# A change to a kernel

A Trainium2 kernel in Tile. Each change is traced through the code before it is run; then its result is given, and at the end why.

## The inputs

From the reference program:

~~~python
D_MODEL = 1024
BATCH = 1
SEQ = 512
DEPTH = 2
EPS = 1e-6
D_FF = 4 * D_MODEL
CONV_CH = D_MODEL // 2
CONV_WIDTH = 31
ATTN_HEAD_DIM = 64
ATTN_HEADS = (D_MODEL // 2) // ATTN_HEAD_DIM
ATTN_WIDTH = ATTN_HEADS * ATTN_HEAD_DIM
MOBA_BLOCK = 256
MOBA_TOP_K = 3
MOBA_Q_CHUNK = 32
AB_IN_WIDTH = 2 * CONV_CH + 3 * ATTN_WIDTH
AB_OUT_WIDTH = CONV_CH + ATTN_WIDTH
LRU_WIDTH = D_MODEL
LRU_HEADS = 8
LRU_BLOCK = LRU_WIDTH // LRU_HEADS
LRU_CONV_WIDTH = 4
LRU_C = 8.0
N_EVEN = (DEPTH + 1) // 2
N_ODD = DEPTH // 2
CHUNK = 64
N_META = 16
ROPE_THETA = 10000.0
A_HEADS = 4
A_DK = 128
A_DV = 128
A_CONV = 4
B_HEADS = 4
B_DH = 128
IDX_HEADS = 8
IDX_DIM = 64
TOPK_MAX = 256
TOPK_DIV = 4
Q_BLOCK = 64
D_FF_2 = 2816
FFN_CONV = 3
A_WIDTH = A_HEADS * A_DV
B_WIDTH = B_HEADS * B_DH
IN_SPLITS = (A_HEADS * A_DK, A_HEADS * A_DK, A_WIDTH, A_WIDTH, A_HEADS, A_HEADS,
             B_WIDTH, B_DH, B_DH, IDX_HEADS * IDX_DIM, IDX_DIM, IDX_HEADS)
IN_COLS = sum(IN_SPLITS)
def setup_inputs(seed=0):
    out = dict(first_inputs(seed))
    for name, value in second_inputs(seed + 1).items():
        if name != "x":
            out[name + "_2"] = value
    return out
def setup_inputs(seed=0):
    import zlib
    import numpy as np
    out = dict(_drawn_inputs(seed))
    spreads = {}
    factors = {'ab_ln_g': 3.021,
     'ab_ln_b': 5.101,
     'c_b_r': 8.0,
     'c_b_i': 8.0,
     'a_out_norm_2': 5.944,
     'q_norm_2': 8.0,
     'k_norm_2': 8.0,
     'kidx_norm_2': 5.868,
     'norm_ffn_2': 2.877}
    for name, (base, spread) in spreads.items():
        noise = np.random.default_rng([zlib.crc32(name.encode()), seed]).standard_normal(out[name].shape)
        drawn = base * np.exp(spread * noise) if base else spread * noise
        out[name] = __import__('jax').numpy.asarray(drawn.astype(out[name].dtype))
    for name, factor in factors.items():
        out[name] = (out[name] * factor).astype(out[name].dtype)
    return out
~~~

## The kernel

This version passes the check below. Parts that the changes do not touch are left out, as marked.

~~~python
import math
from contextlib import ExitStack
import numpy as np
import concourse.bass as bass
import concourse.tile as tile
from concourse import mybir
F32 = mybir.dt.float32
F32R = mybir.dt.float32r
I32 = mybir.dt.int32
AF = mybir.ActivationFunctionType
ALU = mybir.AluOpType
AX = mybir.AxisListType
PSUM = bass.MemoryType.PSUM
P = 128
D = 1024
KB = D // P
S = 512
META = 16
T2 = S + META
EPS = 1e-6
NEG = -1.0e30
SQ2PI = math.sqrt(2.0 / math.pi)
class K:
    def __init__(self, ctx, tc, a):
        self.tc, self.nc, self.a = tc, tc.nc, a
        self.V, self.S, self.G, self.PE = tc.nc.vector, tc.nc.scalar, tc.nc.gpsimd, tc.nc.tensor
# ... lines 27 to 32 stand in the diff
        return f"{s}_{self.n}"
    def t(self, pool, shape, tag, dt=F32, bufs=None):
        kw = {} if bufs is None else {"bufs": bufs}
        return pool.tile(shape, dt, name=self.name(tag), tag=tag, **kw)
    def setup(self):
        nc, cp = self.nc, self.cp
        self.ident = cp.tile([P, P], F32, name="ident")
# ... lines 40 to 61 left out
    def cols(self, name, i, n):
        c, o = self.vec[name]
# ... lines 64 to 82 stand in the diff
        if T == S:
            if self.wide:
                ps = self.t(self.pp, [P, 2, 512], "mm", bufs=2)[:, 0, :]
            else:
                ps = self.t(self.pp, [P, 512], "mm", bufs=4)
            return ps, [(ps, 0, S)], ps
        ps = self.t(self.pp, [P, 2, 512], "mm", bufs=2)
        h = T2 // 2
# ... lines 91 to 112 stand in the diff
        else:
            self.S.copy(hi, x)
        (lo_engine or self.V).tensor_tensor(lo, x, hi.bitcast(F32), op=ALU.subtract)
    def norm_begin(self, T):
        self.xparts = [(self.t(self.xp, [P, T2], f"xh{k}", F32R)[:, :T],
                        self.t(self.xp, [P, T2], f"xl{k}", F32R)[:, :T]) for k in range(KB)]
# ... lines 119 to 121 left out
        hi, lo = self.xparts[kb]
        self.S.activation(hi, x, AF.Copy, scale=gain)
        self.V.scalar_tensor_tensor(lo, x, gain, hi.bitcast(F32), op0=ALU.mult, op1=ALU.subtract)
# ... lines 125 to 131 left out
        V = self.V
# ... lines 133 to 135 left out
        V.tensor_scalar(yi, xi, 1, None, op0=ALU.logical_shift_right)
        V.tensor_scalar(yi, yi, -1.0, float(0x5f3759df), op0=ALU.mult, op1=ALU.add)
        for _ in range(4):
# ... lines 139 to 147 left out
        ps = self.aux()
        for i, t0, n in self.tok_tiles(T):
# ... lines 150 to 157 left out
        dg = self.t(self.sp, [P, 4, P], "diag", bufs=1)
        self.V.tensor_tensor(dg, self.ident[:, None, :].to_broadcast([P, 4, P]),
                             r[:, :4, None].to_broadcast([P, 4, P]), op=ALU.mult)
        ps = self.aux()
        self.PE.matmul(ps, lhsT=self.ones, rhs=dg.rearrange("p a b -> p (a b)"), start=True, stop=True)
# ... lines 163 to 173 left out
        self.rT = self.rsqrt(c, list(c.shape), "rn")
        self.rbc = self.spread(self.rT, T, "rbc")
    def load_x(self, nxt):
# ... lines 177 to 179 left out
        with self.tc.tile_pool(name="xin", bufs=1) as xi:
# ... lines 181 to 190 left out
    def residual(self, nb, ps, T, half=False):
        x = self.x[nb][:, T2 - T:]
        self.V.scalar_tensor_tensor(self.v3(x, T), ps, 0.5 if half else 1.0, self.v3(x, T), op0=ALU.mult, op1=ALU.add)
    def mixer_ab(self, nxt):
# ... lines 195 to 201 stand in the diff
            self.nc.scalar.dma_start(tab, a["c_alibi"])
# ... lines 203 to 237 left out
            self.dense(w_in[:, 512:1024], self.xparts, S, ev_gate)
            qk = [self.t(mp, [P, S], f"qk{b}") for b in range(8)]
# ... lines 240 to 255 stand in the diff
                o = self.t(wk, [P, 512], "attno")
# ... lines 257 to 269 stand in the diff
                    V.reciprocal(m[:, 3:4], m[:, 2:3])
# ... lines 271 to 277 stand in the diff
                        PE.matmul(po[:, :64], lhsT=pts[:, P * j:P * j + P], rhs=vt[j][:, 64 * h:64 * h + 64],
                                  start=j == 0, stop=j == i)
                    S_.activation(o[:, 64 * h:64 * h + 64], po[:, :64], AF.Copy, scale=m[:, 3:4])
                pt = self.aux()
# ... lines 282 to 305 left out
            for b in range(4):
# ... lines 307 to 312 left out
                S_.activation(t, y, AF.Tanh)
# ... lines 314 to 346 stand in the diff
            V.tensor_tensor(r2, self.rbc, self.rbc, op=ALU.mult)
            parts = self.xparts
            for half in range(2):
                hid = [(self.t(hp, [P, S], f"hh{b}", F32R), self.t(hp, [P, S], f"hl{b}", F32R)) for b in range(16)]
# ... lines 351 to 358 left out
                def down(nb, ps):
                    t = self.t(wk, [P, S], "down")
                    V.tensor_tensor(t, ps, r2, op=ALU.mult)
# ... lines 362 to 374 stand in the diff
            wi = self.t(mp, [P, 8, P], "wi")
# ... lines 376 to 378 left out
            sp = self.softplus(mp, lam, -1.0, [P, 8])
# ... lines 380 to 417 left out
            def ev_g(b, ps):
                g = self.t(wk, [P, S], "gg")
                u = self.t(wk, [P, S], "gu")
                V.tensor_tensor(g, ps, self.rbc, op=ALU.mult)
                S_.activation(u, g, AF.Square)
                V.tensor_scalar(u, u, 0.044715 * SQ2PI, SQ2PI, op0=ALU.mult, op1=ALU.add)
                G.tensor_tensor(u, u, g, op=ALU.mult)
                S_.activation(u, u, AF.Tanh)
                V.scalar_tensor_tensor(g, u, 1.0, g, op0=ALU.add, op1=ALU.mult)
                V.scalar_tensor_tensor(g, g, 0.5, h[b], op0=ALU.mult, op1=ALU.mult)
                yp[b] = (self.t(mp, [P, S], f"wt{b}", F32R), self.t(mp, [P, S], f"yl{b}", F32R))
                self.split(g, *yp[b])
# ... lines 430 to 437 left out
        V, S_ = self.V, self.S
# ... lines 439 to 444 left out
        V.tensor_tensor(e, e, x, op=ALU.min)
        S_.activation(e, e, AF.Exp)
        V.tensor_scalar(u, e, 1.0, None, op0=ALU.add)
        S_.activation(l, u, AF.Ln)
        V.tensor_scalar(d, u, 1.0, None, op0=ALU.subtract)
        V.tensor_scalar(r, d, 0.0, None, op0=ALU.is_equal)
        V.tensor_tensor(l, l, r, op=ALU.add)
        V.tensor_tensor(d, d, r, op=ALU.add)
        V.reciprocal(d, d)
        V.tensor_tensor(l, l, d, op=ALU.mult)
        V.tensor_tensor(l, l, e, op=ALU.mult)
        V.tensor_scalar(r, x, sign, 0.0, op0=ALU.mult, op1=ALU.max)
        V.tensor_tensor(r, r, l, op=ALU.add)
        return r
    def load_meta(self):
        with self.tc.tile_pool(name="meta", bufs=1) as mp:
# ... lines 461 to 471 left out
        self.sacc1 = self.t(self.xp, [P, T2], "sacc1")[:, :S]
    def turn_block(self, kb):
        S_, V, G = self.S, self.V, self.G
        x, m = self.x[kb][:, META:], self.x[kb][:, :META]
        hi, lo = self.xparts[kb]
        gain, fin, gg = self.col("norm_mix", kb), self.col("final_norm", kb), self.gg[:, kb:kb + 1]
        S_.activation(hi[:, META:], x, AF.Copy, scale=gg)
        V.scalar_tensor_tensor(lo[:, META:], x, gg, hi[:, META:].bitcast(F32), op0=ALU.mult, op1=ALU.subtract)
# ... lines 480 to 486 stand in the diff
        if kb:
            G.tensor_tensor(self.sacc, self.sacc, sq, op=ALU.add)
            G.tensor_tensor(self.sacc1, self.sacc1, s1, op=ALU.add)
    def turn_end(self):
        V = self.V
# ... lines 492 to 494 left out
        V.tensor_tensor(q, r1, r1, op=ALU.mult)
        V.tensor_tensor(c[:, :4], c[:, :4], q, op=ALU.mult)
        V.tensor_scalar(c, c, EPS, None, op0=ALU.add)
        rT = self.rsqrt(c, [P, 5], "rn")
        V.tensor_tensor(rT[:, :4], rT[:, :4], r1, op=ALU.mult)
        self.rT = rT
        self.rbc = self.spread(rT, T2, "rbc")
        f = self.spread(r1, S, "sacc1")
        for k in range(KB):
            x = self.x[k][:, META:]
# ... lines 505 to 515 stand in the diff
        a, V, S_, G, PE, nc = self.a, self.V, self.S, self.G, self.PE, self.nc
        w_in = a["w_in_2"][l]
        H4 = range(4)
        tiles = [(4, 0, META)] + [(i, META + P * i, P) for i in range(4)]
# ... lines 520 to 526 stand in the diff
            es1 = ExitStack()
# ... lines 528 to 533 stand in the diff
                nc.scalar.dma_start(tabI[i], a["c_ropeI"][i])
                nc.scalar.dma_start(tabA[i], a["c_ropeA"][i])
            tabT = self.t(ip, [P, 2, 5, 32], "tabT")
            nc.scalar.dma_start(tabT, a["c_ropeT"])
# ... lines 538 to 546 stand in the diff
            nc.sync.dma_start(r3(raw)[:, :, 8:80], wv[:, :, 3336:3408])
            S_.copy(hi[:, :640], raw[:, :640])
            V.tensor_tensor(lo[:, :640], raw[:, :640], hi[:, :640].bitcast(F32), op=ALU.subtract)
            view, halves, ps = self.mm(T2)
            for k in range(KB):
                xh, xl = self.xparts[k]
# ... lines 553 to 612 left out
            def ev_qk(name, h, out):
                def ev(b, ps):
                    hh = h + b
                    p5 = self.aux()
                    squares(ps, 0, p5)
                    V.tensor_copy(sq5[:, hh, :4], p5[:, :4])
                    V.tensor_copy(sq5[:META, hh, 4:5], p5[:META, 4:5])
                    raw = self.t(wk, [P, 3 + T2], "ax")[:, :T2]
                    S_.activation(self.v3(raw, T2), ps, AF.Copy, scale=self.col(name, l))
                    self.rope(raw, tabA, self.rotA, out[b], wk)
                return ev
            def ev_v(b, ps):
                raw = self.t(wk, [P, 3 + T2], "ax")[:, :T2]
                S_.copy(self.v3(raw, T2), ps)
                for i, t0, n in tiles:
# ... lines 628 to 637 stand in the diff
            qsc = self.t(sm, [P, 5, 5], "qsc")
            V.tensor_tensor(qsc, f5, rT[:, None, :].to_broadcast([P, 5, 5]), op=ALU.mult)
            kbc = self.spread(qsc[:, 4, :], T2, "sacc")
            V.tensor_tensor(kT, kT, kbc, op=ALU.mult)
            qn = self.t(sm, [P, 5, 4], "qn")
# ... lines 643 to 649 stand in the diff
                for h in range(8):
# ... lines 651 to 656 left out
                    if h == 0:
                        V.tensor_scalar(sc, t[:, :W], iw[:, i, h:h + 1], None, op0=ALU.mult)
# ... lines 659 to 664 stand in the diff
            G.memset(cs5, 4.0)
            def ev_a(b, ps):
# ... lines 667 to 685 left out
            def ev_z(b, ps):
                z = self.t(wk, [P, T2], "ac")
                t = self.t(wk, [P, T2], "sqq")
# ... lines 689 to 707 stand in the diff
                    V.max(m8, src)
                    if it < 15:
                        V.match_replace(out=w, in_to_replace=m8, in_values=src, imm_value=-3.0e38)
# ... lines 711 to 770 stand in the diff
            T = lambda n: self.t(sm, T54, n)
# ... lines 772 to 810 left out
# ... lines 811 to 817 stand in the diff
                return x[:n, :4 * n].rearrange("p (h c) -> p h c", h=4)
            def h128(x, n):
                return x[:n].rearrange("p (h c) -> p h c", h=4)
# ... lines 821 to 839 stand in the diff
                for h in H4:
                    PE.matmul(hn(pg, n)[:, h, :], lhsT=self.ones[:n, :n], rhs=dg[:n, h, :n], start=True, stop=True)
                dec = d("dec")
                for h in H4:
                    V.scalar_tensor_tensor(dec[:n, h, :n], hn(pg, n)[:, h, :], gc[:n, i, h:h + 1], self.mneg[:n, :n],
                                           op0=ALU.subtract, op1=ALU.add)
                S_.activation(dec[:n, :, :n], dec[:n, :, :n], AF.Exp)
# ... lines 847 to 853 stand in the diff
                pkk = self.aux()
                for h in H4:
                    PE.matmul(hn(pkk, n)[:, h, :], lhsT=k2[h][:, t0:t0 + n], rhs=k2[h][:, t0:t0 + n], start=True, stop=True)
                mt = dec
# ... lines 858 to 863 stand in the diff
                    PE.matmul(hn(pb, n)[:, h, :], lhsT=self.ones[:n, :n], rhs=db[:n, h, :n], start=True, stop=True)
                V.tensor_tensor(mt[:n, :, :n], mt[:n, :, :n], hn(pb, n), op=ALU.mult)
                X, XT = d("X"), d("XT")
# ... lines 867 to 873 stand in the diff
                        p0 = self.aux()
                        for h in H4:
                            PE.transpose(hn(p0, n)[:, h, :], ct[:n, h, :n], self.ident[:n, :n])
                        V.tensor_tensor(X[:n, :, :n], idb, hn(p0, n), op=ALU.subtract)
                        V.tensor_tensor(XT[:n, :, :n], idb, ct[:n, :, :n], op=ALU.subtract)
                    else:
# ... lines 880 to 886 stand in the diff
                            for h in H4:
# ... lines 888 to 896 left out
                for h in H4:
# ... lines 898 to 916 stand in the diff
                        PE.matmul(p1[:, h, :], lhsT=wT[:, h, :n], rhs=st_[:, h, :], start=True, stop=True)
                    V.tensor_tensor(u[:n], u[:n], p1, op=ALU.subtract)
# ... lines 919 to 932 stand in the diff
                if st_ is not None:
# ... lines 934 to 937 left out
                    V.tensor_tensor(o[:n], o[:n], po, op=ALU.add)
# ... lines 939 to 945 stand in the diff
# ... lines 946 to 950 left out
# ... lines 951 to 957 stand in the diff
                    hi, lo = oparts[h]
                    S_.copy(hi[:, t0:t0 + n], t[:, h, :n])
# ... lines 960 to 965 stand in the diff
            for b in range(8):
                cs = slice(P * b, P * b + P)
                t = []
                for br, wn in enumerate(("w_branch_a_2", "w_branch_b_2")):
                    wh, wl = self.weight(a[wn][l][:, cs], 4, P)
# ... lines 971 to 973 left out
                    for k in H4:
                        xh, xl = oparts[4 * br + k]
# ... lines 976 to 979 left out
                    V.scalar_tensor_tensor(self.v3(g, T2), self.v3(g, T2), 1.0, view, op0=ALU.add, op1=ALU.mult)
# ... lines 981 to 991 stand in the diff
        w_up, w_down = a["w_up_2"][l], a["w_down_2"][l]
# ... lines 993 to 999 stand in the diff
            V.tensor_scalar(rh, self.rbc, 0.5, None, op0=ALU.mult)
            parts = self.xparts
            rbc = self.rbc
            TD = S if out is not None else T2
            for half in range(2):
                hid = [(self.t(hp, [P, T2], f"hh{b}", F32R), self.t(hp, [P, T2], f"hl{b}", F32R)) for b in range(NB)]
# ... lines 1006 to 1031 left out
                def down(nb, ps):
# ... lines 1033 to 1036 left out
                    if half:
                        if out is None:
                            nxt.block(nb)
# ... lines 1040 to 1046 stand in the diff
        def put(nb, pool):
# ... lines 1048 to 1063 left out
        self.mask0 = ld("mask0", [P, P], a["c_mask"][2])
        self.lmask = ld("lmask", [P, 7, P], a["c_mask"][3:10].rearrange("a p c -> p a c"))
        self.bgh = cp.tile([P, 32], F32, name="bgh")
# ... lines 1067 to 1069 left out
        self.k, self.name, self.l, self.T = k, name, l, T
# ... lines 1071 to 1092 left out
    rot = np.zeros((2, P, P), f4)
    for m in range(P):
        k = m + 64 if m < 64 else m - 64
        rot[0, k, m] = -1.0 if m < 64 else 1.0
        k = m + 32 if m % 64 < 32 else m - 32
        rot[1, k, m] = -1.0 if m % 64 < 32 else 1.0
# ... lines 1099 to 1110 left out
def body(tc, a, out):
    with ExitStack() as ctx:
# ... lines 1113 to 1118 stand in the diff
        with tc.tile_pool(name="ps1", bufs=1, space=PSUM) as k.pp:
# ... lines 1120 to 1138 left out
        with tc.tile_pool(name="ps2", bufs=1, space=PSUM) as k.pp:
# ... lines 1140 to 1158 left out
~~~

## The check

Each version is built for the chip and then run in the instruction-level simulator with its race detector on. The run must end, and the outputs must be finite and agree with the reference within bounds. A version can fail by a data race, a semaphore race, a deadlock, NaN or inf, wrong values, a read of memory that it has not written, or a refusal by the build. The simulator fills memory that was never written with NaN and refuses most reads of bytes that still belong to an earlier tile. Tile gives a tile its slot at its first write; tiles of one tag take their slots in the order in which the code first writes them, while other ready work may be reordered; a deadlock over slots is found when the kernel is built.

## Change 1, to the kernel above

~~~diff
--- before.py
+++ after.py
@@ -27,6 +27,8 @@
         self.cp = ctx.enter_context(tc.tile_pool(name="const", bufs=1))
         self.xp = ctx.enter_context(tc.tile_pool(name="xp", bufs=1))
         self.sp = ctx.enter_context(tc.tile_pool(name="sp", bufs=2))
+        self.wp = ctx.enter_context(tc.tile_pool(name="wp", bufs=2))
+        self.lo = tc.nc.vector
         self.n = 0
     def name(self, s):
         self.n += 1
@@ -64,19 +66,15 @@
         return c[:, o + i:o + i + n]
     def aux(self, shape=None):
         return self.t(self.pp, [P, 512] if shape is None else shape, "aux", bufs=4)
-    def weights(self, es, cols, raw=2):
-        self.n += 1
-        self.wp = es.enter_context(self.tc.tile_pool(name=f"wp{self.n}", bufs=2, reuse_waits="tile"))
-        self.wn, self.wraw = cols, raw
     def weight(self, ap, kb, cols, lo_engine=None):
-        raw = self.t(self.wp, [P, self.wn], "wraw", bufs=self.wraw)
-        hi = self.t(self.wp, [P, self.wn], "whi", F32R)
-        lo = self.t(self.wp, [P, self.wn], "wlo", F32R)
+        raw = self.t(self.wp, [P, KB * P], "wraw", bufs=3)
+        hi = self.t(self.wp, [P, KB * P], "whi", F32R)
+        lo = self.t(self.wp, [P, KB * P], "wlo", F32R)
         n = kb * cols
         self.nc.sync.dma_start(raw[:, :n].rearrange("p (k c) -> p k c", k=kb),
                                ap.rearrange("(k p) c -> p k c", p=P))
         self.S.copy(hi[:, :n], raw[:, :n])
-        (lo_engine or self.V).tensor_tensor(lo[:, :n], raw[:, :n], hi[:, :n].bitcast(F32), op=ALU.subtract)
+        (lo_engine or self.lo).tensor_tensor(lo[:, :n], raw[:, :n], hi[:, :n].bitcast(F32), op=ALU.subtract)
         r = lambda x: x[:, :n].rearrange("p (k c) -> p k c", k=kb)
         return r(hi), r(lo)
     def mm(self, T):
@@ -91,22 +89,22 @@
         return ps[:, :, :h], [(ps[:, 0, :h], 0, h), (ps[:, 1, :h], h, T2)], ps
     def v3(self, x, T):
         return x if T == S else x.rearrange("p (a t) -> p a t", a=2)
-    def dense(self, w, parts, T, evac, cols=256, lo_engine=None, first=0):
+    def dense(self, w, parts, T, evac, first=0, order=None):
         kb = len(parts)
-        n = w.shape[1]
-        for c0 in range(0, n, cols):
-            c1 = min(n, c0 + cols)
-            wh, wl = self.weight(w[:, c0:c1], kb, c1 - c0, lo_engine)
-            for b0 in range(0, c1 - c0, P):
-                m = min(P, c1 - c0 - b0)
-                view, halves, ps = self.mm(T)
-                for k in range(kb):
+        for b in range(w.shape[1] // P):
+            view, halves, ps = self.mm(T)
+            n = 0
+            for k0 in range(0, kb, KB):
+                k1 = min(kb, k0 + KB)
+                wh, wl = self.weight(w[P * k0:P * k1, P * b:P * b + P], k1 - k0, P)
+                for k in order or range(k0, k1):
                     xh, xl = parts[k]
-                    for j, (wt, xt) in enumerate(((wh, xh), (wh, xl), (wl, xh))):
+                    for wt, xt in ((wh, xh), (wh, xl), (wl, xh)):
                         for o, t0, t1 in halves:
-                            self.PE.matmul(o[:m], lhsT=wt[:, k, b0:b0 + m], rhs=xt[:, t0:t1],
-                                           start=k == 0 and j == 0, stop=k == kb - 1 and j == 2)
-                evac(first + (c0 + b0) // P, view)
+                            self.PE.matmul(o, lhsT=wt[:, k - k0, :], rhs=xt[:, t0:t1],
+                                           start=n == 0, stop=n == 3 * kb - 1)
+                        n += 1
+            evac(first + b, view)
     def split(self, x, hi, lo, lo_engine=None, hi_engine=None):
         if hi_engine is self.V:
             self.V.tensor_copy(hi, x)
@@ -195,7 +193,6 @@
         a, V, S_, G, PE = self.a, self.V, self.S, self.G, self.PE
         w_in, w_out = a["ab_w_in"][0], a["ab_w_out"][0]
         with ExitStack() as es:
-            self.weights(es, 2048)
             mp = es.enter_context(self.tc.tile_pool(name="ab", bufs=1))
             wk = es.enter_context(self.tc.tile_pool(name="abw", bufs=2))
             tab = self.t(mp, [P, 512], "tab")
@@ -240,16 +237,15 @@
             self.dense(w_in[:, 1024:2048], self.xparts, S,
                        lambda b, ps: V.tensor_tensor(qk[b], ps, self.rbc, op=ALU.mult))
             vt = [self.t(mp, [P, 512], f"vt{i}") for i in range(4)]
-            for c in range(2):
-                wh, wl = self.weight(w_in[:, 2048 + 256 * c:2304 + 256 * c], KB, 256)
+            def ev_v(b, ps):
+                t = self.t(wk, [P, S], "gate")
+                V.tensor_tensor(t, ps, self.rbc, op=ALU.mult)
+                pt = self.aux()
                 for i in range(4):
-                    ps = self.t(self.pp, [P, 512], "mm", bufs=4)
-                    for k in range(KB):
-                        xh, xl = self.xparts[k]
-                        for j, (xt, wt) in enumerate(((xh, wh), (xl, wh), (xh, wl))):
-                            PE.matmul(ps[:, :256], lhsT=xt[:, P * i:P * i + P], rhs=wt[:, k, :],
-                                      start=k == 0 and j == 0, stop=k == KB - 1 and j == 2)
-                    S_.activation(vt[i][:, 256 * c:256 * c + 256], ps[:, :256], AF.Copy, scale=self.rT[:, i:i + 1])
+                    PE.transpose(pt[:, P * i:P * i + P], t[:, P * i:P * i + P], self.ident)
+                for i in range(4):
+                    S_.copy(vt[i][:, P * b:P * b + P], pt[:, P * i:P * i + P])
+            self.dense(w_in[:, 2048:2560], self.xparts, S, ev_v)
             yp = [None] * 4 + [(self.t(mp, [P, S], f"yh{b}", F32R), self.t(mp, [P, S], f"yl{b}", F32R)) for b in range(4)]
             for i in range(4):
                 W = P * (i + 1)
@@ -257,13 +253,13 @@
                 for h in range(8):
                     r0 = 64 * (h % 2)
                     q, k = qk[h // 2], qk[4 + h // 2]
-                    ps = self.aux()
+                    ps = self.t(self.pp, [P, 512], "mm", bufs=4)
                     PE.matmul(ps[:, :W], lhsT=q[r0:r0 + 64, P * i:P * i + P], rhs=k[r0:r0 + 64, :W],
                               start=True, stop=True)
-                    s = self.t(wk, [P, 512], "attns")
+                    s = self.t(self.xp, [P, T2], f"xh{h}")[:, :512]
                     V.scalar_tensor_tensor(s[:, :W], tab[:, 512 - W:], 8.0 * 2.0 ** -(h + 1), ps[:, :W],
                                            op0=ALU.mult, op1=ALU.add)
-                    m = self.t(wk, [P, 4], "attnm")
+                    m = self.t(wk, [P, 4], "attnm", bufs=8)
                     V.tensor_reduce(m[:, 0:1], s[:, :W], axis=AX.X, op=ALU.max)
                     V.tensor_scalar(m[:, 1:2], m[:, 0:1], -0.125, None, op0=ALU.mult)
                     S_.activation(s[:, :W], s[:, :W], AF.Exp, bias=m[:, 1:2], scale=0.125, accum_out=m[:, 2:3])
@@ -271,7 +267,7 @@
                     pt = self.aux()
                     for j in range(i + 1):
                         PE.transpose(pt[:, P * j:P * j + P], s[:, P * j:P * j + P], self.ident)
-                    pts = self.t(wk, [P, 512], "attnp")
+                    pts = self.t(self.xp, [P, T2], f"xl{h}")[:, :512]
                     S_.copy(pts[:, :W], pt[:, :W])
                     po = self.aux()
                     for j in range(i + 1):
@@ -314,33 +310,16 @@
                 V.scalar_tensor_tensor(y, t, 1.0, y, op0=ALU.add, op1=ALU.mult)
                 yp[b] = (self.t(mp, [P, S], f"qk{4 + b}", F32R), self.t(mp, [P, S], f"vt{b}", F32R))
                 self.split(y, *yp[b])
-            order = [4, 5, 6, 7, 0, 1, 2, 3]
             nxt.begin()
             def ev(nb, ps):
                 self.residual(nb, ps, S)
                 nxt.block(nb)
-            self.dense_rows(w_out, [yp[i] for i in order], order, S, ev)
+            self.dense(w_out, yp, S, ev, order=[4, 5, 6, 7, 0, 1, 2, 3])
             nxt.end()
-    def dense_rows(self, w, parts, order, T, evac):
-        self.dense(w, [p for _, p in sorted(zip(order, parts))], T, evac) if order == sorted(order) else \
-            self._dense_rows(w, parts, order, T, evac)
-    def _dense_rows(self, w, parts, order, T, evac):
-        kb = len(order)
-        for c0 in range(0, w.shape[1], 256):
-            wh, wl = self.weight(w[:, c0:c0 + 256], kb, 256)
-            for b0 in (0, P):
-                view, halves, ps = self.mm(T)
-                for i, (k, (xh, xl)) in enumerate(zip(order, parts)):
-                    for j, (wt, xt) in enumerate(((wh, xh), (wh, xl), (wl, xh))):
-                        for o, t0, t1 in halves:
-                            self.PE.matmul(o, lhsT=wt[:, k, b0:b0 + P], rhs=xt[:, t0:t1],
-                                           start=i == 0 and j == 0, stop=i == kb - 1 and j == 2)
-                evac((c0 + b0) // P, view)
     def mlp1(self, l, nxt):
         a, V, S_, G = self.a, self.V, self.S, self.G
         w_up, w_down = a["w_up"][l], a["w_down"][l]
         with ExitStack() as es:
-            self.weights(es, 2048)
             hp = es.enter_context(self.tc.tile_pool(name="hid", bufs=1))
             wk = es.enter_context(self.tc.tile_pool(name="hidw", bufs=2))
             r2 = self.t(hp, [P, S], "r2")
@@ -362,13 +341,12 @@
                     V.tensor_tensor(self.x[nb][:, META:], self.x[nb][:, META:], t, op=ALU.add)
                     if half:
                         nxt.block(nb)
-                self.dense(w_down[2048 * half:2048 * half + 2048, :], hid, S, down, cols=P)
+                self.dense(w_down[2048 * half:2048 * half + 2048, :], hid, S, down)
             nxt.end()
     def mixer_c(self, nxt):
         a, V, S_, G, PE = self.a, self.V, self.S, self.G, self.PE
         w_in, w_out = a["c_w_in"][0], a["c_w_out"][0]
         with ExitStack() as es:
-            self.weights(es, 2048)
             mp = es.enter_context(self.tc.tile_pool(name="lru", bufs=1))
             wk = es.enter_context(self.tc.tile_pool(name="lruw", bufs=2))
             wr = self.t(mp, [P, 8, P], "wr")
@@ -480,7 +458,7 @@
         S_.activation(hi[:, :META], m, AF.Copy, scale=gain)
         V.scalar_tensor_tensor(lo[:, :META], m, gain, hi[:, :META].bitcast(F32), op0=ALU.mult, op1=ALU.subtract)
         sq = self.sacc if kb == 0 else self.t(self.sp, [P, T2], "sq")
-        s1 = self.sacc1 if kb == 0 else self.t(self.sp, [P, T2], "sq1", bufs=1)[:, :S]
+        s1 = self.sacc1 if kb == 0 else self.t(self.sp, [P, 4, P], "diag", bufs=1).rearrange("p a b -> p (a b)")
         S_.activation(sq[:, META:], x, AF.Square, scale=fin)
         S_.activation(sq[:, :META], m, AF.Square)
         S_.activation(s1, x, AF.Square)
@@ -505,11 +483,12 @@
             V.scalar_tensor_tensor(x, x, self.col("final_norm", k), f, op0=ALU.mult, op1=ALU.mult)
     def rope(self, raw, tab, rot, out, pool):
         h = T2 // 2
-        ps = self.t(self.pp, [P, 2, 512], "mm", bufs=2)
+        t = self.t(pool, [P, T2], "ac")
         for a in range(2):
-            self.PE.matmul(ps[:, a, :h], lhsT=rot, rhs=raw[:, h * a:h * a + h], start=True, stop=True)
-        t = self.t(pool, [P, T2], "ac")
-        self.V.tensor_tensor(self.v3(t, T2), ps[:, :, :h], self.v3(tab[1], T2), op=ALU.mult)
+            ps = self.aux()
+            c = slice(h * a, h * a + h)
+            self.PE.matmul(ps[:, :h], lhsT=rot, rhs=raw[:, c], start=True, stop=True)
+            self.V.tensor_tensor(t[:, c], ps[:, :h], tab[1][:, c], op=ALU.mult)
         self.G.tensor_tensor(raw, raw, tab[0], op=ALU.mult)
         self.V.tensor_tensor(out, raw, t, op=ALU.add)
     def mixer_2(self, l, nxt):
@@ -520,7 +499,6 @@
         with ExitStack() as es:
             pool = lambda name, bufs=1, e=es: e.enter_context(
                 self.tc.tile_pool(name=f"{name}{l}", bufs=bufs, reuse_waits="tile"))
-            self.weights(es, 1024)
             wk = pool("m2w", 2)
             mp = pool("m2")
             sm = pool("m2s")
@@ -528,6 +506,9 @@
             ap = pool("m2a", 1, es1)
             es2 = ExitStack()
             ip = pool("m2i", 1, es2)
+            xd = self.xd
+            for b in range(KB):
+                nc.scalar.dma_start(xd[l, b], self.x[b])
             tabA = [self.t(ip, [P, T2], f"tabA{i}") for i in range(2)]
             tabI = [self.t(ip, [P, T2], f"tabI{i}") for i in range(2)]
             for i in range(2):
@@ -538,9 +519,9 @@
             rows = self.t(sm, [P, 72], "rows")
             for o, n, av in ((0, 4, a["a_log_2"][l]), (4, 4, a["dt_bias_2"][l]), (8, 64, a["kidx_norm_2"][l])):
                 nc.scalar.dma_start(rows[:, o:o + n], bass.AP(tensor=av.tensor, offset=av.offset, ap=[[0, P], [1, n]]))
-            raw = self.t(self.wp, [P, self.wn], "wraw", bufs=self.wraw)
-            hi = self.t(self.wp, [P, self.wn], "whi", F32R)
-            lo = self.t(self.wp, [P, self.wn], "wlo", F32R)
+            raw = self.t(self.wp, [P, KB * P], "wraw", bufs=3)
+            hi = self.t(self.wp, [P, KB * P], "whi", F32R)
+            lo = self.t(self.wp, [P, KB * P], "wlo", F32R)
             r3 = lambda x: x[:, :640].rearrange("p (k c) -> p k c", k=KB)
             wv = w_in.rearrange("(k p) c -> p k c", p=P)
             nc.sync.dma_start(r3(raw)[:, :, 0:8], wv[:, :, 2048:2056])
@@ -628,10 +609,10 @@
                     pv = self.aux()
                     PE.transpose(pv[:n, :P], raw[:, t0:t0 + n], self.ident)
                     S_.activation(vt[:n, i, :], pv[:n, :P], AF.Copy, scale=rT[:n, i:i + 1])
-            self.dense(w_in[:, 2824:3336], self.xparts, T2, ev_iq, cols=P)
-            self.dense(w_in[:, 2568:2696], self.xparts, T2, ev_qk("k_norm", 4, [kT]), cols=P)
-            self.dense(w_in[:, 2056:2568], self.xparts, T2, ev_qk("q_norm", 0, qT), cols=P)
-            self.dense(w_in[:, 2696:2824], self.xparts, T2, ev_v, cols=P)
+            self.dense(w_in[:, 2824:3336], self.xparts, T2, ev_iq)
+            self.dense(w_in[:, 2568:2696], self.xparts, T2, ev_qk("k_norm", 4, [kT]))
+            self.dense(w_in[:, 2056:2568], self.xparts, T2, ev_qk("q_norm", 0, qT))
+            self.dense(w_in[:, 2696:2824], self.xparts, T2, ev_v)
             V.scalar_tensor_tensor(sq5, sq5, 1.0 / P, rr[:, None, :].to_broadcast([P, 5, 5]), op0=ALU.mult, op1=ALU.mult)
             V.tensor_scalar(sq5, sq5, EPS, None, op0=ALU.add)
             f5 = self.rsqrt(sq5, [P, 5, 5], "f5")
@@ -643,7 +624,7 @@
             qp = self.t(sm, [P, 5, 4], "qp")
             V.tensor_scalar(qp, qsc[:, :4, :].rearrange("p h i -> p i h"), P ** -0.5, None, op0=ALU.mult)
             V.tensor_scalar(qn, qp, -1.0, None, op0=ALU.mult)
-            score = [None] + [self.t(ip, [P, P * (i + 1)], f"score{i}") for i in range(1, 4)]
+            score = [None] + [self.t(ap, [P, P * (i + 1)], f"score{i}") for i in range(1, 4)]
             for i in range(1, 4):
                 W = P * (i + 1)
                 sc = score[i]
@@ -659,6 +640,7 @@
                     else:
                         V.scalar_tensor_tensor(sc, t[:, :W], iw[:, i, h:h + 1], sc, op0=ALU.mult, op1=ALU.add)
                 G.memset(sc[:64, W - 64:], -3.0e38)
+            es2.close()
             qkv = [self.t(mp, [P, T2], f"qkv{b}") for b in range(12)]
             sz = [self.t(mp, [P, T2], f"sz{b}") for b in H4]
             cs5 = self.t(sm, [P, 8, 5], "cs5")
@@ -689,19 +671,13 @@
                 V.tensor_tensor(self.v3(z, T2), ps, self.v3(self.rbc, T2), op=ALU.mult)
                 S_.activation(t, z, AF.Tanh, scale=0.5)
                 V.scalar_tensor_tensor(sz[b], t, 1.0, z, op0=ALU.add, op1=ALU.mult)
-            self.dense(w_in[:, 0:1536], self.xparts, T2, ev_a, cols=P)
-            self.dense(w_in[:, 1536:2048], self.xparts, T2, ev_z, cols=P)
-            gd = self.gd
-            def ev_g(b, ps):
-                g = self.t(wk, [P, T2], "ac")
-                V.tensor_tensor(self.v3(g, T2), ps, self.v3(self.rbc, T2), op=ALU.mult)
-                S_.activation(g, g, AF.Tanh, bias=self.bgh[:, 16 * l + b:16 * l + b + 1], scale=0.5)
-                nc.scalar.dma_start(gd[l, b], g)
-            self.dense(a["w_gate_2"][l], self.xparts, T2, ev_g, cols=P)
-            mask = [self.mask0] + [self.t(ap, [P, P * (i + 1)], f"mask{i}") for i in range(1, 4)]
-            for i in range(1, 4):
+            self.dense(w_in[:, 0:1536], self.xparts, T2, ev_a)
+            self.dense(w_in[:, 1536:2048], self.xparts, T2, ev_z)
+            tp = pool("m2t", 2, es1)
+            mask = [self.mask0] + score[1:]
+            def select(i):
                 W = P * (i + 1)
-                w = self.t(wk, [P, 512], "selw")[:, :W]
+                w = self.t(tp, [P, 512], "selw", bufs=3)[:, :W]
                 m8 = self.t(wk, [P, 8], "m8", bufs=3)
                 src = score[i]
                 for it in range(16):
@@ -711,60 +687,61 @@
                         src = w
                 thr = m8[:, 7:8]
                 n1 = self.t(wk, [P, 1], "seln")
-                gt = mask[i]
+                gt = self.t(tp, [P, 512], "selw", bufs=3)[:, :W]
                 V.tensor_scalar(gt, score[i], thr, 0.0, op0=ALU.is_gt, op1=ALU.add, accum_out=n1)
                 V.tensor_scalar(n1, n1, -1.0, 128.0, op0=ALU.mult, op1=ALU.add)
                 V.tensor_scalar(w, score[i], thr, None, op0=ALU.is_equal)
-                cum = self.t(wk, [P, T2], "sqq")[:, :512][:, :W]
+                cum = self.t(tp, [P, 512], "selw", bufs=3)[:, :W]
                 V.tensor_tensor_scan(cum, w, w, 0.0, op0=ALU.add, op1=ALU.max)
                 V.scalar_tensor_tensor(w, cum, n1, w, op0=ALU.is_le, op1=ALU.mult)
                 V.tensor_tensor(gt, gt, w, op=ALU.add)
-                V.tensor_scalar(gt, gt, 1.0, -NEG, op0=ALU.subtract, op1=ALU.mult)
-            es2.close()
-            dp = pool("m2t", 2, es1)
-            oparts = [(self.t(self.xp, [P, T2], f"xh{b}", F32R), self.t(self.xp, [P, T2], f"xl{b}", F32R)) for b in range(8)]
+                V.tensor_scalar(score[i], gt, 1.0, -NEG, op0=ALU.subtract, op1=ALU.mult)
+            ob = [self.t(self.xp, [P, T2], f"x{h}") for h in H4]
             def attend(i, t0, n):
                 W = META if n == META else META + P * (i + 1)
-                s = self.t(dp, [P, 4, T2], "s", bufs=1)
-                pm = self.aux()
-                for h in H4:
-                    PE.matmul(pm[:n, META * h:META * h + META], lhsT=qT[h][:, t0:t0 + n], rhs=kT[:, :META],
-                              start=True, stop=True)
-                V.tensor_copy(s[:n, :, :META], pm[:n, :64].rearrange("p (h c) -> p h c", h=4))
-                if W > META:
-                    for h in H4:
-                        ps = self.aux()
-                        PE.matmul(ps[:, :W - META], lhsT=qT[h][:, t0:t0 + n], rhs=kT[:, META:W], start=True, stop=True)
-                        V.tensor_tensor(s[:, h, META:W], ps[:, :W - META], mask[i], op=ALU.add)
-                m = self.t(wk, [P, 3, 4], "attm")
-                V.tensor_reduce(m[:n, 0, :], s[:n, :, :W], axis=AX.X, op=ALU.max)
-                V.tensor_tensor(m[:n, 0, :], m[:n, 0, :], qn[:n, i, :], op=ALU.mult)
-                for h in H4:
-                    S_.activation(s[:n, h, :W], s[:n, h, :W], AF.Exp, bias=m[:n, 0, h:h + 1],
-                                  scale=qp[:n, i, h:h + 1], accum_out=m[:n, 1, h:h + 1])
-                V.reciprocal(m[:n, 2, :], m[:n, 1, :])
-                po = self.aux()[:, :4 * n].rearrange("p (h c) -> p h c", h=4)
-                for h in H4:
-                    V.tensor_scalar(s[:n, h, :W], s[:n, h, :W], m[:n, 2, h:h + 1], None, op0=ALU.mult)
-                    pmt = self.aux()
-                    PE.transpose(pmt[:META, :n], s[:n, h, :META], self.ident[:n, :n])
-                    tm = self.t(dp, [META, P], "ptm")
-                    S_.copy(tm[:, :n], pmt[:META, :n])
+                for hp in range(2):
+                    hs = (2 * hp, 2 * hp + 1)
+                    s = self.t(tp, [P, 2, T2], "s", bufs=3)
+                    pm = self.aux()
+                    for j, h in enumerate(hs):
+                        PE.matmul(pm[:n, META * j:META * j + META], lhsT=qT[h][:, t0:t0 + n], rhs=kT[:, :META],
+                                  start=True, stop=True)
+                    V.tensor_copy(s[:n, :, :META], pm[:n, :2 * META].rearrange("p (h c) -> p h c", h=2))
                     if W > META:
-                        ptr = self.aux()
-                        for j in range(i + 1):
-                            PE.transpose(ptr[:, P * j:P * j + P], s[:, h, META + P * j:META + P * j + P], self.ident)
-                        tp = self.t(dp, [P, 512], "ptr")
-                        S_.copy(tp[:, :W - META], ptr[:, :W - META])
-                    PE.matmul(po[:, h, :], lhsT=vt[:META, 4, :], rhs=tm[:, :n], start=True, stop=W == META)
-                    if W > META:
-                        for j in range(i + 1):
-                            PE.matmul(po[:, h, :], lhsT=vt[:, j, :], rhs=tp[:, P * j:P * j + P], start=False, stop=j == i)
-                for h in H4:
-                    hi, lo = oparts[4 + h]
-                    S_.copy(hi[:, t0:t0 + n], po[:, h, :])
-                    V.tensor_tensor(lo[:, t0:t0 + n], po[:, h, :], hi[:, t0:t0 + n].bitcast(F32), op=ALU.subtract)
+                        for j, h in enumerate(hs):
+                            ps = self.aux()
+                            PE.matmul(ps[:, :W - META], lhsT=qT[h][:, t0:t0 + n], rhs=kT[:, META:W],
+                                      start=True, stop=True)
+                            V.tensor_tensor(s[:, j, META:W], ps[:, :W - META], mask[i], op=ALU.add)
+                    m = self.t(wk, [P, 3, 2], "attm", bufs=4)
+                    V.tensor_reduce(m[:n, 0, :], s[:n, :, :W], axis=AX.X, op=ALU.max)
+                    V.tensor_tensor(m[:n, 0, :], m[:n, 0, :], qn[:n, i, 2 * hp:2 * hp + 2], op=ALU.mult)
+                    for j, h in enumerate(hs):
+                        S_.activation(s[:n, j, :W], s[:n, j, :W], AF.Exp, bias=m[:n, 0, j:j + 1],
+                                      scale=qp[:n, i, h:h + 1], accum_out=m[:n, 1, j:j + 1])
+                    V.reciprocal(m[:n, 2, :], m[:n, 1, :])
+                    po = self.aux()[:, :2 * n].rearrange("p (h c) -> p h c", h=2)
+                    for j, h in enumerate(hs):
+                        V.tensor_scalar(s[:n, j, :W], s[:n, j, :W], m[:n, 2, j:j + 1], None, op0=ALU.mult)
+                        pmt = self.aux()
+                        PE.transpose(pmt[:META, :n], s[:n, j, :META], self.ident[:n, :n])
+                        tm = self.t(tp, [META, P], "ptm")
+                        S_.copy(tm[:, :n], pmt[:META, :n])
+                        PE.matmul(po[:, j, :], lhsT=vt[:META, 4, :], rhs=tm[:, :n], start=True, stop=W == META)
+                        if W > META:
+                            ptr = self.aux()
+                            for c in range(i + 1):
+                                PE.transpose(ptr[:, P * c:P * c + P], s[:, j, META + P * c:META + P * c + P], self.ident)
+                            pt = self.t(tp, [P, 512], "ptr")
+                            S_.copy(pt[:, :W - META], ptr[:, :W - META])
+                            for c in range(i + 1):
+                                PE.matmul(po[:, j, :], lhsT=vt[:, c, :], rhs=pt[:, P * c:P * c + P],
+                                          start=False, stop=c == i)
+                    for j, h in enumerate(hs):
+                        S_.copy(ob[h][:, t0:t0 + n], po[:, j, :])
             for t in tiles:
+                if 1 <= t[0] < 4:
+                    select(t[0])
                 attend(*t)
             es1.close()
             T54 = [P, 5, 4]
@@ -811,7 +788,7 @@
             V.tensor_scalar(s2, s2, 1.0 / P, None, op0=ALU.mult)
             hg = self.t(sm, [P, 1], "hg")
             V.tensor_scalar(hg, self.col("a_out_norm", l), 0.5, None, op0=ALU.mult)
-            dp = pool("m2d", 2)
+            dp = pool("m2d", 3)
             q2, k2, v2 = qkv[0:4], qkv[4:8], qkv[8:12]
             prep = {}
             def hn(x, n):
@@ -821,19 +798,19 @@
             def dn_prep(i, t0, n):
                 d = lambda tag, bufs=None: self.t(dp, [P, 4, P], tag, bufs=bufs)
                 b4 = lambda x, m: x[:n, i, :, None].to_broadcast([n, 4, m])
-                pk = h128(self.aux(), n)
-                for h in H4:
-                    PE.transpose(pk[:, h, :], k2[h][:, t0:t0 + n], self.ident)
-                kbe, kd, vb = d("kbe", 3), d("kd", 3), d("vb", 3)
-                V.tensor_tensor(kbe[:n], pk, b4(be, P), op=ALU.mult)
-                for h in H4:
-                    S_.activation(kd[:n, h, :], pk[:, h, :], AF.Copy, scale=kd_[:n, i, h:h + 1])
+                vb = d("vb", 5)
+                if i != 4:
+                    kbe = d("kbe", 4)
+                    pk = h128(self.aux(), n)
+                    for h in H4:
+                        PE.transpose(pk[:, h, :], k2[h][:, t0:t0 + n], self.ident)
+                    V.tensor_tensor(kbe[:n], pk, b4(be, P), op=ALU.mult)
                 pv = h128(self.aux(), n)
                 for h in H4:
                     PE.transpose(pv[:, h, :], v2[h][:, t0:t0 + n], self.ident)
                 for h in H4:
                     S_.activation(vb[:n, h, :], pv[:, h, :], AF.Copy, scale=vb_[:n, i, h:h + 1])
-                dg, db = d("dg"), d("dg")
+                dg = d("dg", 1)
                 idb = self.ident[:n, None, :n].to_broadcast([n, 4, n])
                 G.tensor_tensor(dg[:n, :, :n], idb, b4(gc, n), op=ALU.mult)
                 pg = self.aux()
@@ -847,7 +824,7 @@
                 pq = self.aux()
                 for h in H4:
                     PE.matmul(hn(pq, n)[:, h, :], lhsT=k2[h][:, t0:t0 + n], rhs=q2[h][:, t0:t0 + n], start=True, stop=True)
-                qkT = d("qkT", 3)
+                qkT = d("qkT", 4) if i != 4 else self.t(dp, [META, 4, META], "qkTm", bufs=1)
                 for h in H4:
                     V.scalar_tensor_tensor(qkT[:n, h, :n], hn(pq, n)[:, h, :], hk[:n, i, h:h + 1], dec[:n, h, :n],
                                            op0=ALU.mult, op1=ALU.mult)
@@ -858,6 +835,7 @@
                 for h in H4:
                     V.scalar_tensor_tensor(mt[:n, h, :n], hn(pkk, n)[:, h, :], hk[:n, i, h:h + 1], dec[:n, h, :n],
                                            op0=ALU.mult, op1=ALU.mult)
+                db = d("dg", 1)
                 G.tensor_tensor(db[:n, :, :n], idb, b4(by, n), op=ALU.mult)
                 pb = self.aux()
                 for h in H4:
@@ -867,7 +845,7 @@
                 lev = 0
                 while (1 << lev) < n:
                     last = (2 << lev) >= n
-                    ct = d("ct")
+                    ct = d("ct", 2)
                     G.tensor_tensor(ct[:n, :, :n], mt[:n, :, :n],
                                     self.lmask[:n, lev, None, :n].to_broadcast([n, 4, n]), op=ALU.mult)
                     if lev == 0:
@@ -880,7 +858,7 @@
                         p1 = self.aux()
                         for h in H4:
                             PE.matmul(hn(p1, n)[:, h, :], lhsT=ct[:n, h, :n], rhs=X[:n, h, :n], start=True, stop=True)
-                        t1 = d("t1")
+                        t1 = d("t1", 2)
                         S_.copy(t1[:n, :, :n], hn(p1, n))
                         if not last:
                             p2 = self.aux()
@@ -898,19 +876,30 @@
                     PE.matmul(pu[:, h, :], lhsT=XT[:n, h, :n], rhs=vb[:n, h, :], start=True, stop=True)
                 u = vb
                 S_.copy(u[:n], pu)
+                if i == 4:
+                    prep[i] = (u, None, qkT)
+                    return
                 pw = self.aux()
                 pw = pw[:, :4 * n].rearrange("p (h c) -> p h c", h=4)
                 for h in H4:
                     PE.matmul(pw[:, h, :], lhsT=kbe[:n, h, :], rhs=XT[:n, h, :n], start=True, stop=True)
                 wT = kbe
                 S_.copy(wT[:, :, :n], pw)
-                prep[i] = (u, wT, kd, qkT)
-            state = [None]
+                prep[i] = (u, wT, qkT)
+            state, n_step = [None], [0]
             def dn_step(i, t0, n):
-                u, wT, kd, qkT = prep[i]
+                u, wT, qkT = prep[i]
                 d = lambda tag, bufs=None: self.t(dp, [P, 4, P], tag, bufs=bufs)
                 b4 = lambda x, m: x[:n, i, :, None].to_broadcast([n, 4, m])
                 st_ = state[0]
+                xt = lambda b: self.t(self.xp, [P, T2], f"x{b}")[:, :512].rearrange("p (h c) -> p h c", h=4)
+                kd, new = xt(4 + n_step[0] % 2), xt(6 + n_step[0] % 2)
+                n_step[0] += 1
+                pk = h128(self.aux(), n)
+                for h in H4:
+                    PE.transpose(pk[:, h, :], k2[h][:, t0:t0 + n], self.ident)
+                for h in H4:
+                    S_.activation(kd[:n, h, :], pk[:, h, :], AF.Copy, scale=kd_[:n, i, h:h + 1])
                 if st_ is not None:
                     p1 = h128(self.aux(), n)
                     for h in H4:
@@ -919,14 +908,13 @@
                 pS = h128(self.aux(), P)
                 for h in H4:
                     PE.matmul(pS[:, h, :], lhsT=kd[:n, h, :], rhs=u[:n, h, :], start=True, stop=True)
-                new = d("state")
                 if st_ is None:
                     V.tensor_copy(new, pS)
                 else:
                     G.tensor_tensor(new, st_, el[:, i, :, None].to_broadcast([P, 4, P]), op=ALU.mult)
                     V.tensor_tensor(new, new, pS, op=ALU.add)
                 state[0] = new
-                o = d("ct")
+                o = d("ct", 2)
                 po = h128(self.aux(), n)
                 for h in H4:
                     PE.matmul(po[:, h, :], lhsT=qkT[:n, h, :n], rhs=u[:n, h, :], start=True, stop=True)
@@ -939,7 +927,7 @@
                 else:
                     V.tensor_copy(o[:n], po)
                 ss = self.t(wk, [P, 4], "oss")
-                sqt = d("dg")
+                sqt = d("dg", 1)
                 for h in H4:
                     S_.activation(sqt[:n, h, :], o[:n, h, :], AF.Square, accum_out=ss[:n, h:h + 1])
                 c = self.t(wk, [P, 4], "osc")
@@ -951,7 +939,7 @@
                 pt = self.aux()[:, :4 * n].rearrange("p (h c) -> p h c", h=4)
                 for h in H4:
                     PE.transpose(pt[:, h, :], o[:n, h, :], self.ident[:n, :n])
-                t = d("t1")
+                t = d("t1", 2)
                 for h in H4:
                     V.scalar_tensor_tensor(t[:, h, :n], pt[:, h, :], hg, sz[h][:, t0:t0 + n], op0=ALU.mult, op1=ALU.mult)
                 for h in H4:
@@ -960,6 +948,17 @@
                     G.tensor_tensor(lo[:, t0:t0 + n], t[:, h, :n], hi[:, t0:t0 + n].bitcast(F32), op=ALU.subtract)
             for t in tiles:
                 dn_prep(*t)
+            gd = self.gd
+            def ev_g(b, ps):
+                g = self.t(wk, [P, T2], "ac")
+                V.tensor_tensor(self.v3(g, T2), ps, self.v3(self.rbc, T2), op=ALU.mult)
+                S_.activation(g, g, AF.Tanh, bias=self.bgh[:, 16 * l + b:16 * l + b + 1], scale=0.5)
+                nc.scalar.dma_start(gd[l, b], g)
+            self.dense(a["w_gate_2"][l], self.xparts, T2, ev_g)
+            oparts = [(self.t(self.xp, [P, T2], f"xh{b}", F32R), self.t(self.xp, [P, T2], f"xl{b}", F32R)) for b in range(8)]
+            for h in H4:
+                self.split(ob[h], *oparts[4 + h])
+            for t in tiles:
                 dn_step(*t)
             yt = [self.t(mp, [P, T2], n, F32R) for n in [f"qkv{b}" for b in range(12)] + [f"sz{b}" for b in H4]]
             y = list(zip(yt[:8], yt[8:]))
@@ -981,11 +980,14 @@
                     t.append(g)
                 V.tensor_tensor(t[0], t[0], t[1], op=ALU.add)
                 self.split(t[0], *y[b])
+            self.x = [self.t(self.xp, [P, T2], f"x{b}") for b in range(KB)]
+            for b in range(KB):
+                nc.scalar.dma_start(self.x[b], xd[l, b])
             nxt.begin()
             def ev(nb, ps):
                 self.residual(nb, ps, T2, half=True)
                 nxt.block(nb)
-            self.dense(a["w_out_2"][l], y, T2, ev, cols=P)
+            self.dense(a["w_out_2"][l], y, T2, ev)
             nxt.end()
     def mlp2(self, l, nxt, out=None):
         a, V, S_, G = self.a, self.V, self.S, self.G
@@ -993,7 +995,6 @@
         F = w_up.shape[1] // 2
         NB = F // P // 2
         with ExitStack() as es:
-            self.weights(es, 2048)
             hp = es.enter_context(self.tc.tile_pool(name=f"hid2{l}", bufs=1))
             wk = es.enter_context(self.tc.tile_pool(name=f"hid2w{l}", bufs=2))
             rh = self.t(hp, [P, T2], "rh")
@@ -1040,7 +1041,7 @@
                         else:
                             out(nb, wk)
                 hv = hid if TD == T2 else [(h[:, META:], l_[:, META:]) for h, l_ in hid]
-                self.dense(w_down[F // 2 * half:F // 2 * half + F // 2, :], hv, TD, down, cols=P)
+                self.dense(w_down[F // 2 * half:F // 2 * half + F // 2, :], hv, TD, down)
             if out is None:
                 nxt.end()
     def store(self, out):
@@ -1113,6 +1114,7 @@
         k = K(ctx, tc, a)
         dr = ctx.enter_context(tc.tile_pool(name="dr", bufs=1, space=bass.MemoryType.DRAM))
         k.gd = dr.tile([2, 16, P, T2], F32, name="gd")
+        k.xd = dr.tile([2, KB, P, T2], F32, name="xd")
         rows = lambda n: a[n].rearrange("a (r p) -> (a r) p", p=P)
         rows3 = lambda n: a[n].rearrange("l j (r p) -> (l j r) p", p=P)
         fn = a["final_norm"].rearrange("(r p) -> r p", p=P)
~~~

### Trace

1. Inventory, in diff order.
   - Setup and weights: one long-lived `wp` pool replaces the pool per stage. Tags `wraw` (3), `whi` and `wlo` (2) are now 1024 columns wide.
   - `dense`: one 128-column block per trip, with the contraction cut into groups of eight; adds `order`.
   - `mixer_ab`: V goes through `dense` plus a transpose. Attention scores use PSUM tag `mm` and SBUF tags `xh{h}`, `xl{h}`. `dense_rows` is gone.
   - `turn_block`: `s1` takes tag `diag`.
   - `rope`: two `aux` banks instead of one `mm` pair.
   - `mixer_2`: `x` is spilled to DRAM `xd` and reloaded. `score` moves to `ap`, and `es2` closes earlier. `select` writes the mask over the score, attention runs in head pairs, and `ob` sits in `x0..x3`. All preps run before all steps, with `kd`/`new` in `x4..x7`. The gate product comes later.

2. Does `dense` open and close each accumulation group correctly? With kb=8: k0=0, k1=8, `n` runs 0 to 23, `start=n == 0`, `stop=n == 23`. With kb=16 (mlp1 down): trips k0=0 and 8, `n` to 47, second weights indexed `k - k0` from 0 to 7. With 11 blocks (2816/128/2): the second trip has k1=11 and 384 columns, and the last `n` is 32 = 3*11-1. `n` increments outside the halves loop, so both banks of a T2 output get `start`. With `order`, kb is 8, so only k0=0 runs and every index is in range; row k of the weight meets `parts[k]`, and yp[4..7] come first as before. Printed widths 512, 128, 1536 and 2048 divide by 128.

3. Do weights fit in 1024 columns? `KB * P` = 1024 against at most 8*128. The branch weights use 4*128=512, and the hand-made `raw` uses 640. Other callers of `weight` or `dense` inside omitted lines cannot be read.

4. V in `mixer_ab`: `t` holds features by tokens times `rbc`. Four transposes fill `pt`, and `vt[i][:, P * b:P * b + P]` receives each [128,128] block. b=0..3 fills all 512 columns before attention reads them. The per-token scale formerly `rT[:, i]` now arrives through `rbc`.

5. Do `s` in `xh{h}` and `pts` in `xl{h}` overwrite live operands? The last printed reader of `xparts` is `self.dense(w_in[:, 2048:2560], ...)`, which precedes them; the later `w_out` product reads `yp`. A slot's new tile waits for the accessors of the old one. At i=0, W=128, columns 0..127 are written and transposed; at i=3, W=512 is within 528. `nxt.begin()` takes the tags again afterwards. The `mm` request is [P,512] with 4 buffers, the form `mm(S)` uses when not wide.

6. `s1` as `diag`: 4*128=512 columns, as x has. For kb=1..7 the tile is written by ACT and read by `G.tensor_tensor(self.sacc1, ...)`, then freed. kb=0 uses `sacc1`. `spread` takes `diag` later, in `turn_end`; no tile is held across that.

7. `rope`: h=264 columns per bank, c = 0:264 then 264:528. Both halves of `t` are written before `V.tensor_tensor(out, raw, t, ...)`. Each V instruction has at most one PSUM input.

8. Spill: `dma_start(xd[l, b], self.x[b])` is the last use of the old `x` until `self.x = [...]` reloads it. Could `ob` overwrite `x0` before the store has read it? The store is an accessor of the old tile, so the slot's release waits for it. The reload reads the `xd` bytes that were written, tracked as DRAM tile accesses as with `gd`; `residual` then uses the rebound list.

9. `es2.close()` earlier: `ip` holds `tabA`, `tabI`, `tabT`, last printed use in the q/k and index work. `score` left `ip`. `qT`, `kT`, `vt` were already used after the older close, so they are outside it. The body of `ev_a` is omitted. The stack stays nested: `tp` opens on `es1` after `ip` has gone.

10. `select(1)`, W=256: `w` slot 0, `gt` slot 1, `cum` slot 2 of `selw`. Trip 0 reads `score` and writes `w`; trips 1..14 run in place on `w`; trip 15 only takes `m8`. `score[i]` is overwritten after its last reads as score, giving 0 or -1e30. `attend` for tile 1 follows, and `mask[1]` is that same tile. Can three slots lock up? Three are live at once, and the next `select` starts after their readers.

11. `attend`, META trip: W=16, so only `tm` is used, and `stop=W == META`. For i=3: W=528, `s[:, j, META:W]` filled. Does j=1's `start=True` destroy j=0's partial sum in bank `po`? The Trainium skill on PSUM says `first_mm` clears bits over the whole bank × quadrants. Here j=0 finishes its chain, META matmul plus four chunks, before j=1's first in code order. The two write one tile from TensorE, whose matmuls the skill says start and complete in program order. `po` is held beside `pmt` and `ptr`: three of four banks. `ob` gets columns 0:16 and 16:528, complete. `tp` is never assigned inside `attend`, so the pool name still resolves.

12. Preps before steps: kept tiles are `vb` 5 for five trips, `kbe` 4 for i=0..3, `qkT` 4 plus one [16,4,16]. i=4 is first in `tiles`, so `st_` is None and its `wT=None` is never indexed. `dg` with one buffer: `dg` is read by the pg matmuls, then `db` takes the slot, with no overlap of need. `ct` 2, `t1` 2 and `sqt` in `dg` agree across uses.

13. Steps: `kd` goes x4,x5,x4,x5,x4 and `new` x6,x7,x6,x7,x6. Step 2 writes x6 while `st_` is x7; state 0's last reader was step 1. `kd[:n]` is written before pS reads `[:n]`. k2 survives, as `yt` takes the qkv tags only after the loop.

14. Gate: `xparts` stay intact until `ev_g`, because `oparts` are created after it. The split then fills oparts[4..7] from `ob`, the steps fill 0..3, and `x` reloads after that. `self.rbc` is reallocated by no printed line in between.

15. Space: `m2d` holds 4+5+4+3+3+3+2+2+1=27 tiles of 2 KiB, against 28 before. Weights are 28 KiB against 48 or 24, offset in `mixer_2` by losing `sq1` and `selw` from the long-lived pools. `m2t` is about 24 KiB and coexists with `ap`, not with `m2d`.

16. Weighing: no printed line gives an unordered access, unwritten read or held-slot cycle. The riskiest access is reuse of `x0..x7` while the residual lives in `xd`; the `xd[l, b]` store before it and the reload into fresh tiles before `residual` close it. Omitted callers keep some doubt. The forecast is a pass.

Verdict before the run: it passes the check (chance of passing: 77 in 100).

### Result

The version passed the check.

## Why change 1 passed

A near version deadlocked:

~~~text
DeadlockException: Deadlock detected!
Tile csum_4060_24972 (needed by I-24973, InstMemset from kernel.py::151) is waiting for a slot of tag 'csum' of pool 'sp' (bufs=2); all of that tag's slots are held by csum_2588_14568, csum_3014_18712.
Tile ax_2456_13552 (needed by I-13553, InstDMACopy from kernel.py::966) is waiting for a slot of tag 'ax' of pool 'm2w0' (bufs=2); all of that tag's slots are held by ax_2446_13481, ax_2451_13515.
Tile vb_2213_11900 (needed by I-11907, InstActivation from kernel.py::810) is waiting for a slot of tag 'vb' of pool 'm2d0' (bufs=4); all of that tag's slots are held by vb_2040_11163, vb_2072_11300, vb_2119_11500, vb_2166_11700.
[cut]
~~~

From that version to this one:

~~~diff
--- before.py
+++ after.py
@@ -799,9 +799,11 @@
                 d = lambda tag, bufs=None: self.t(dp, [P, 4, P], tag, bufs=bufs)
                 b4 = lambda x, m: x[:n, i, :, None].to_broadcast([n, 4, m])
-                pk = h128(self.aux(), n)
-                for h in H4:
-                    PE.transpose(pk[:, h, :], k2[h][:, t0:t0 + n], self.ident)
-                kbe, vb = d("kbe", 4), d("vb", 4)
-                V.tensor_tensor(kbe[:n], pk, b4(be, P), op=ALU.mult)
+                vb = d("vb", 5)
+                if i != 4:
+                    kbe = d("kbe", 4)
+                    pk = h128(self.aux(), n)
+                    for h in H4:
+                        PE.transpose(pk[:, h, :], k2[h][:, t0:t0 + n], self.ident)
+                    V.tensor_tensor(kbe[:n], pk, b4(be, P), op=ALU.mult)
                 pv = h128(self.aux(), n)
                 for h in H4:
@@ -823,5 +825,5 @@
                 for h in H4:
                     PE.matmul(hn(pq, n)[:, h, :], lhsT=k2[h][:, t0:t0 + n], rhs=q2[h][:, t0:t0 + n], start=True, stop=True)
-                qkT = d("qkT", 4)
+                qkT = d("qkT", 4) if i != 4 else self.t(dp, [META, 4, META], "qkTm", bufs=1)
                 for h in H4:
                     V.scalar_tensor_tensor(qkT[:n, h, :n], hn(pq, n)[:, h, :], hk[:n, i, h:h + 1], dec[:n, h, :n],
@@ -875,4 +877,7 @@
                 u = vb
                 S_.copy(u[:n], pu)
+                if i == 4:
+                    prep[i] = (u, None, qkT)
+                    return
                 pw = self.aux()
                 pw = pw[:, :4 * n].rearrange("p (h c) -> p h c", h=4)
~~~

The easiest place to break is `m2d`, now that all five `dn_prep` calls run before any `dn_step`. `u = vb`, `wT = kbe` and `qkT` sit in `prep[i]` until the steps, so each tile that a step still reads needs its own slot (META's `wT` is never read by its step).

The near version had `d("vb", 4)`. The message shows the fifth, `vb_2213_11900`, waiting on four held slots. The holders are likely the preps of the first four tiles, META first.

The META step would free a slot after its pS and po matmuls, the last readers of `u`. The pS matmul needs `kd`, which is read from `pk` in PSUM tag `aux`. Tiles of one tag are first written in code order, so that `aux` tile follows all of the fifth prep's, including `pu`. `pu` reads `vb`, which waits. The cycle closes, as far as the printed lines show; the message is cut. The `csum` and `ax` waits are likely downstream.

Now `vb = d("vb", 5)` gives five slots. META (`i == 4`) skips `kbe`, puts its `qkT` in `qkTm` and returns before `wT`; i = 0..3 fill `d("kbe", 4)` and `d("qkT", 4)` exactly. `None` is safe as `wT` because META is first in `tiles`, with `st_` None. The parent ran `dn_step(*t)` after each prep, so `vb` with 3 sufficed. The rule comes from the statement of Tile under "The check" and from the message.

On a chip. No chip run of this version is shown, and a pass in the simulator leaves that open.

The trace in hindsight. The forecast was right. Step 12 decided it: five `vb`, four `kbe`, four `qkT` plus the META tile, and `wT=None` never indexed. It counts the slots but does not say why a step cannot run early to free one.

Step 15 is false in "against 28 before": the printed tags give kbe 3, kd 3, vb 3, qkT 3 and two each of dg, dec, X, XT, ct, t1 and state, 26 in all. Its new count of 27 is right for the 2 KiB tiles.

Steps 3, 9 and 14 leaned on left-out lines (other weight callers, `ev_a`, `rbc`). The pass settles those doubts for the build and simulator only.

To carry over. When a change splits an interleaved prepare-and-use loop into two loops, count the tiles each tag must hold between them, and check whether the freeing step itself needs a slot of a tag that is first written in code order.
